# A change to a kernel

A Trainium2 kernel in Tile. Each change is traced through the code before it is run; then its result is given, and at the end why.

## The inputs

From the reference program:

~~~python
D_MODEL = 1024
BATCH = 1
SEQ = 1024
DEPTH = 2
CHUNK = 64
EPS = 1e-6
M_HEADS = 4
M_V = D_MODEL // 8
M_QK = M_V // 2
M_CONV = 4
G_HEADS = 4
G_V = D_MODEL // 16
G_QK = G_V // 2
G_RANK = 16
G_NORMALIZER = 16.0
R_HEADS = 4
R_V = D_MODEL // 16
R_QK = R_V // 2
ROPE_BASE = 10000.0
MAX_OFFSET = 4096
D_FF = 4 * D_MODEL
M_QK_W = M_HEADS * M_QK
M_V_W = M_HEADS * M_V
G_QK_W = G_HEADS * G_QK
G_V_W = G_HEADS * G_V
R_QK_W = R_HEADS * R_QK
R_V_W = R_HEADS * R_V
MIX = M_V_W + G_V_W + R_V_W
IN_SIZES = (M_QK_W, M_QK_W, M_V_W, M_HEADS, M_HEADS, M_V_W,
            G_QK_W, G_QK_W, G_V_W, G_RANK, G_V_W,
            R_QK_W, R_QK_W, R_V_W, R_V_W)
IN_COLS = sum(IN_SIZES)
kernel_name = 'hybrid_mlstm_gla_retention_sandwich'
_drawn_inputs = setup_inputs
def setup_inputs(seed: int = 0) -> dict:
    key = jax.random.key(seed)
    ks = jax.random.split(key, 20)
    f32 = jnp.float32
    def nrm(k, shape, scale):
        return jax.random.normal(k, shape, f32) * scale
    def gain(k, width):
        return 1.0 + nrm(k, (DEPTH, width), 0.02)
    x = nrm(ks[0], (BATCH, SEQ, D_MODEL), 1.0)
    offsets = jax.random.randint(ks[1], (BATCH, 1), 0, MAX_OFFSET, dtype=jnp.int32)
    positions = (offsets + jnp.arange(SEQ, dtype=jnp.int32)[None, :]).astype(jnp.int32)
    return {
        'x': x,
        'positions': positions,
        'norm_pre_mix': gain(ks[2], D_MODEL),
        'norm_post_mix': gain(ks[3], D_MODEL),
        'norm_pre_ffn': gain(ks[4], D_MODEL),
        'norm_post_ffn': gain(ks[5], D_MODEL),
        'w_in': nrm(ks[6], (DEPTH, D_MODEL, IN_COLS), D_MODEL ** -0.5),
        'mlstm_conv_w': nrm(ks[7], (DEPTH, M_CONV, 2 * M_QK_W), M_CONV ** -0.5),
        'mlstm_i_bias': nrm(ks[8], (DEPTH, M_HEADS), 0.1),
        'mlstm_f_bias': jnp.linspace(3.0, 6.0, M_HEADS, dtype=f32)[None, :] + nrm(ks[9], (DEPTH, M_HEADS), 0.1),
        'mlstm_norm': gain(ks[10], M_V_W),
        'gla_w_up': nrm(ks[11], (DEPTH, G_RANK, G_QK_W), G_RANK ** -0.5),
        'gla_gate_bias': nrm(ks[12], (DEPTH, G_QK_W), 0.1),
        'gla_norm': gain(ks[13], G_V_W),
        'ret_norm': gain(ks[14], R_V_W),
        'w_out': nrm(ks[15], (DEPTH, MIX, D_MODEL), MIX ** -0.5),
        'w_ff1': nrm(ks[16], (DEPTH, D_MODEL, D_FF), D_MODEL ** -0.5),
        'w_ff2': nrm(ks[17], (DEPTH, D_FF, D_MODEL), D_FF ** -0.5),
    }
def setup_inputs(seed=0):
    import zlib
    import numpy as np
    out = dict(_drawn_inputs(seed))
    spreads = {}
    factors = {'norm_pre_ffn': 2.846,
     'norm_post_ffn': 2.947,
     'mlstm_i_bias': 64.0,
     'mlstm_norm': 19.214,
     'gla_norm': 25.9,
     'ret_norm': 26.569,
     'norm_post_mix': 2.947}
    for name, (base, spread) in spreads.items():
        noise = np.random.default_rng([zlib.crc32(name.encode()), seed]).standard_normal(out[name].shape)
        drawn = base * np.exp(spread * noise) if base else spread * noise
        out[name] = __import__('jax').numpy.asarray(drawn.astype(out[name].dtype))
    for name, factor in factors.items():
        out[name] = (out[name] * factor).astype(out[name].dtype)
    return out
~~~

## The kernel

This version passes the check below. Parts that the changes do not touch are left out, as marked.

~~~python
import math
from contextlib import ExitStack
import numpy as np
import concourse.bass as bass
import concourse.tile as tile
from concourse import mybir
from concourse._compat import with_exitstack
F32 = mybir.dt.float32
F32R = mybir.dt.float32r
I32 = mybir.dt.int32
U8 = mybir.dt.uint8
AF = mybir.ActivationFunctionType
ALU = mybir.AluOpType
PSUM = bass.MemoryType.PSUM
DRAM = bass.MemoryType.DRAM
P = 128
D = 1024
T = 1024
DEPTH = 2
KT = D // P
NH = 2
TH = T // NH
NC = TH // P
QT = 256
EPS = 1e-6
DFF = 4 * D
LEVELS = (64, 32, 16, 8, 4, 2, 1)
VW = 516
BIG = 1e30
WPRIO = 6000
XPRIO = 8000
EPRIO = 9000
NPRIO = 2500
PROWS = 114
@with_exitstack
def hybrid_trunk(ctx, tc, a, out):
    nc = tc.nc
    V, S, G, PE = nc.vector, nc.scalar, nc.gpsimd, nc.tensor
    cp = ctx.enter_context(tc.tile_pool(name="cp", bufs=1))
    wp = ctx.enter_context(tc.tile_pool(name="wp", bufs=3))
    up = ctx.enter_context(tc.tile_pool(name="up", bufs=16))
    accp = ctx.enter_context(tc.tile_pool(name="accp", bufs=8))
    tp = ctx.enter_context(tc.tile_pool(name="tp", bufs=4))
    np_ = ctx.enter_context(tc.tile_pool(name="np_", bufs=2))
    m1 = ctx.enter_context(tc.tile_pool(name="m1", bufs=1))
    m2 = ctx.enter_context(tc.tile_pool(name="m2", bufs=2))
    dr = ctx.enter_context(tc.tile_pool(name="dr", bufs=1, space=DRAM))
    pd = ctx.enter_context(tc.tile_pool(name="pd", bufs=2, space=PSUM))
    psc = ctx.enter_context(tc.tile_pool(name="psc", bufs=2, space=PSUM))
    pac = ctx.enter_context(tc.tile_pool(name="pac", bufs=3, space=PSUM))
    ptr = ctx.enter_context(tc.tile_pool(name="ptr", bufs=1, space=PSUM))
    dma = nc.sync.dma_start
    def after(later, earlier):
        tc.add_manual_dep(later.ins, earlier.ins.name,
                          mybir.DependencyInfo(mybir.DependencyClass.Sync, mybir.DependencyReason.DATA), reason="order")
    def behind(later, earlier):
        tc.add_manual_dep(later.ins, earlier.ins.name,
                          mybir.DependencyInfo(mybir.DependencyClass.NoSync, mybir.DependencyReason.DATA), reason="order")
    def const(name, shape, dt=F32):
        t = cp.tile(shape, dt, tag=name, name=name)
        dma(out=t, in_=a[name])
        return t
# ... lines 63 to 65 left out
    ones = cp.tile([P, P], F32, tag="ones", name="ones")
    G.memset(ones, 1.0)
    zeros = cp.tile([P, 1], F32, tag="zeros", name="zeros")
    G.memset(zeros, 0.0)
    epsc = cp.tile([P, 1], F32, tag="epsc", name="epsc")
    G.memset(epsc, EPS)
    onec = cp.tile([P, 1], F32, tag="onec", name="onec")
    G.memset(onec, 1.0)
    hD = [dr.tile([KT, P, TH], F32, tag=f"hD{h}", name=f"hD{h}") for h in range(NH)]
    pre_row = m1.tile([16, P], F32, tag="ge", name="pre_row", bufs=2)
    dma(out=pre_row, in_=a["norm_pre_mix"].rearrange("l (k p) -> (l k) p", p=P))
    prm = cp.tile([P, PROWS], F32, tag="prm", name="prm")
    pps = ptr.tile([P, 512], F32, tag="tr", name="pps0")
    PE.transpose(pps[:, 0:16], pre_row, ident[:16, :16])
    V.tensor_copy(out=prm[:, 0:16], in_=pps[:, 0:16])
    def load_params():
        prow = m1.tile([P, P], F32, tag="ge", name="prow", bufs=2)
        G.memset(prow, 0.0)
        for nm, r, n in (("norm_post_mix", 16, 16), ("norm_pre_ffn", 32, 16), ("norm_post_ffn", 48, 16),
                         ("mlstm_norm", 64, 8), ("gla_norm", 72, 4), ("ret_norm", 76, 4)):
            dma(out=prow[r:r + n, :], in_=a[nm].rearrange("l (k p) -> (l k) p", p=P))
        dma(out=prow[80:112, :], in_=a["mlstm_conv_w"].rearrange("l t (k p) -> (l t k) p", p=P))
        dma(out=prow[112:114, :], in_=a["gla_gate_bias"])
        pps = ptr.tile([P, 512], F32, tag="tr", name="pps1")
        PE.transpose(pps[:, 0:P], prow, ident)
        V.tensor_copy(out=prm[:, 16:PROWS], in_=pps[:, 16:PROWS])
    def pcol(l, key, i):
        if key == "mixn":
            c = 64 + 4 * l + i if i < 4 else 72 + 2 * l + i - 4 if i < 6 else 76 + 2 * l + i - 6
        elif key == "conv":
            c = 80 + 16 * l + i
        elif key == "gbias":
            c = 112 + l
        else:
            c = {"pre_mix": 0, "post_mix": 16, "pre_ffn": 32, "post_ffn": 48}[key] + 8 * l + i
        return prm[:, c:c + 1]
    ibs = cp.tile([4, DEPTH], F32, tag="ibs", name="ibs")
    fbs = cp.tile([4, DEPTH], F32, tag="fbs", name="fbs")
    ib = [ibs[:, l:l + 1] for l in range(DEPTH)]
    fb = [fbs[:, l:l + 1] for l in range(DEPTH)]
    def load_small():
        with nc.allow_non_contiguous_dma(reason="16 biases"):
            dma(out=ibs, in_=a["mlstm_i_bias"].rearrange("l h -> h l"))
            dma(out=fbs, in_=a["mlstm_f_bias"].rearrange("l h -> h l"))
    cosD = dr.tile([P, T], F32, tag="cosD", name="cosD")
    sinD = dr.tile([P, T], F32, tag="sinD", name="sinD")
    def rotary(hold):
        TWO_PI = 2.0 * math.pi
# ... lines 114 to 117 left out
        MAGIC = 12582912.0
        PI_LO = float(np.nextafter(np.float32(math.pi), np.float32(0)))
        halfpi = cp.tile([P, 1], F32, tag="halfpi", name="halfpi")
        G.memset(halfpi, math.pi / 2)
        posi = a["positions"]
        for s0 in range(0, T, 512):
            pi = accp.tile([P, 512], I32, tag="acc", name=f"pi{s0}")
            dma(out=pi, in_=posi[0:1, s0:s0 + 512].to_broadcast([P, 512]))
            ang = accp.tile([P, 512], F32, tag="acc", name=f"ang{s0}")
            conv = V.tensor_copy(out=ang, in_=pi)
# ... lines 128 to 130 left out
            kk = accp.tile([P, 512], F32, tag="acc", name=f"kk{s0}")
# ... lines 132 to 136 left out
            sn = accp.tile([P, 512], F32, tag="acc", name=f"sn{s0}")
# ... lines 138 to 141 left out
            cs = accp.tile([P, 512], F32, tag="acc", name=f"cs{s0}")
# ... lines 143 to 146 left out
    cb = cp.tile([P, 768], F32, tag="c_b", name="c_b")
    lmask, dm, gin = cb[:, 0:128], cb[:, 128:640], cb[:, 640:768]
    lvm = cp.tile([P, len(LEVELS) * 64], U8, tag="lvm", name="lvm")
    def load_masks():
        dma(out=cb, in_=a["c_b"])
        lvf = m1.tile([P, len(LEVELS) * 64], F32, tag="mqk", name="lvf")
        dma(out=lvf, in_=a["c_lvm"])
        V.tensor_copy(out=lvm, in_=lvf)
    def zeroed(name, shape):
        t = cp.tile(shape, F32, tag=name, name=name)
        G.memset(t, 0.0)
        return t
# ... lines 159 to 165 left out
    def wslot(src, n, name):
        with tc.high_priority(offset=WPRIO):
            raw = wp.tile([P, 4, 272], F32, tag="raw", name=f"r_{name}")
            dma(out=raw[:, :, :n], in_=src.rearrange("(k p) c -> p k c", p=P))
            hi = wp.tile([P, 4, 272], F32R, tag="whi", name=f"h_{name}")
            lo = wp.tile([P, 4, 272], F32R, tag="wlo", name=f"l_{name}")
            S.copy(out=hi[:, :, :n], in_=raw[:, :, :n])
            V.tensor_tensor(out=lo[:, :, :n], in0=raw[:, :, :n], in1=hi[:, :, :n].bitcast(F32), op=ALU.subtract)
        return hi, lo
    def mm3(ps, ah, al, bh, bl, start, stop):
        PE.matmul(ps, al, bh, start=start, stop=False)
        PE.matmul(ps, ah, bl, start=False, stop=False)
        PE.matmul(ps, ah, bh, start=False, stop=stop)
    def split(src, name):
        hi = up.tile([P, TH], F32R, tag="uh", name=f"uh_{name}")
        lo = up.tile([P, TH], F32R, tag="ul", name=f"ul_{name}")
        S.copy(out=hi, in_=src)
        V.tensor_tensor(out=lo, in0=src, in1=hi.bitcast(F32), op=ALU.subtract)
        return hi, lo
    def fm_group(w, u, evac, name):
        nk = w.shape[0] // 512
        sl = [wslot(w[512 * k:512 * (k + 1), :], 256, f"{name}_{k}") for k in range(nk)]
        ps = [pd.tile([P, 512], F32, tag="d", name=f"d_{name}_{m}") for m in range(2)]
        for k in range(nk):
            for m in range(2):
                for j in range(4):
                    uh, ul = u[4 * k + j]
                    mm3(ps[m], sl[k][0][:, j, m * P:(m + 1) * P], sl[k][1][:, j, m * P:(m + 1) * P],
                        uh, ul, k == 0 and j == 0, k == nk - 1 and j == 3)
                if k == nk - 1:
                    with tc.high_priority(offset=EPRIO):
                        evac(m, ps[m])
    def tm_group(w, u, evac, name):
        n = w.shape[1]
        sl = [wslot(w[512 * k:512 * (k + 1), :], n, f"{name}_{k}") for k in range(2)]
        for c in range(NC):
            ps = pd.tile([P, 512], F32, tag="d", name=f"d_{name}_{c}")
            for kt in range(KT):
                uh, ul = u[kt]
                cs = slice(c * P, (c + 1) * P)
                wh, wl = sl[kt // 4]
                mm3(ps[:, :n], uh[:, cs], ul[:, cs], wh[:, kt % 4, :n], wl[:, kt % 4, :n], kt == 0, kt == KT - 1)
            with tc.high_priority(offset=EPRIO):
                evac(c, ps)
    def sumsq_add(ss, sq, first, eng=V):
        if first:
            return sq
        eng.tensor_tensor(out=ss, in0=ss, in1=sq, op=ALU.add)
        return ss
    def newton(r, v):
        V.tensor_tensor(out=v, in0=v, in1=r, op=ALU.mult)
        V.tensor_tensor(out=v, in0=v, in1=r, op=ALU.mult)
        V.tensor_scalar(out=v, in0=v, scalar1=-0.5, scalar2=1.5, op0=ALU.mult, op1=ALU.add)
        V.tensor_tensor(out=r, in0=r, in1=v, op=ALU.mult)
    def rstd_of(ss, name):
        ps = psc.tile([P, 512], F32, tag="sc", name=f"nps_{name}")
        PE.matmul(ps, ones, ss, start=True, stop=True)
        v = np_.tile([P, TH], F32, tag="nt", name=f"nv_{name}", bufs=3)
        V.tensor_scalar(out=v, in0=ps, scalar1=1.0 / D, scalar2=EPS, op0=ALU.mult, op1=ALU.add)
        r = ss
        S.activation(out=r, in_=v, func=AF.Ln)
        S.activation(out=r, in_=r, func=AF.Exp, scale=-0.5)
        newton(r, v)
        return r
    def square_sum(tiles, name):
        ss = None
        for kt in range(KT):
            if kt == 0:
                ss = np_.tile([P, TH], F32, tag="ss", name=f"ss_{name}", bufs=3)
                S.activation(out=ss, in_=tiles[0], func=AF.Square)
            else:
                sq = np_.tile([P, TH], F32, tag="nt", name=f"sq_{name}_{kt}", bufs=3)
                S.activation(out=sq, in_=tiles[kt], func=AF.Square)
                G.tensor_tensor(out=ss, in0=ss, in1=sq, op=ALU.add)
        return ss
    def pre_norm(h, l, key, name):
        r = rstd_of(square_sum(h, name), name)
        u = []
        for kt in range(KT):
            w = np_.tile([P, TH], F32, tag="nt", name=f"w_{name}_{kt}", bufs=3)
            V.scalar_tensor_tensor(out=w, in0=h[kt], scalar=pcol(l, key, kt), in1=r, op0=ALU.mult, op1=ALU.mult)
            u.append(split(w, f"{name}_{kt}"))
        return u
    def post_norm(half, acc, ss, l, key, name, store):
        r = rstd_of(ss, name)
        for kt in range(KT):
            hl = tp.tile([P, TH], F32, tag="hl", name=f"hl_{name}_{kt}", bufs=2)
            dma(out=hl, in_=hD[half][kt])
            V.tensor_tensor(out=acc[kt], in0=acc[kt], in1=r, op=ALU.mult)
            V.scalar_tensor_tensor(out=acc[kt], in0=acc[kt], scalar=pcol(l, key, kt), in1=hl, op0=ALU.mult, op1=ALU.add)
            if store:
                dma(out=hD[half][kt], in_=acc[kt])
        return acc
    class Proj:
        def __init__(self, l, half):
            n = f"{l}{half}"
            self.l, self.half, self.n = l, half, n
            self.fm = dr.tile([8, P, TH], F32, tag=f"pf{n}", name=f"pf{n}")
            self.v = dr.tile([TH, D], F32, tag=f"pv{n}", name=f"pv{n}")
            self.gate = dr.tile([8, P, TH], F32, tag=f"pg{n}", name=f"pg{n}")
            self.y = dr.tile([8, P, TH], F32, tag=f"py{n}", name=f"py{n}")
            self.gi = dr.tile([2, 2, 4, QT], F32, tag=f"gi{n}", name=f"gi{n}")
            self.gst = m2.tile([P, NC, 80], F32, tag="gst", name=f"gst{n}")
            G.memset(self.gst, 0.0)
    def gate_evac(pj, t0, silu):
        def f(m, ps):
            t = t0 + m
            nm = f"g{pj.n}_{t}"
            x = tp.tile([P, TH], F32, tag="tmp", name=f"gx_{nm}")
            S.copy(out=x, in_=ps)
            z = tp.tile([P, TH], F32, tag="tmp", name=f"gz_{nm}")
            S.activation(out=z, in_=x, func=AF.Abs)
            S.activation(out=z, in_=z, func=AF.Exp, scale=-1.0)
            S.activation(out=z, in_=z, func=AF.Ln, bias=onec)
            V.scalar_tensor_tensor(out=z, in0=x, scalar=0.0, in1=z, op0=ALU.min, op1=ALU.subtract)
            S.activation(out=z, in_=z, func=AF.Exp)
            gc = pcol(pj.l, "mixn", t)
            if silu:
                V.scalar_tensor_tensor(out=z, in0=x, scalar=gc, in1=z, op0=ALU.mult, op1=ALU.mult)
            else:
                V.tensor_scalar(out=z, in0=z, scalar1=gc, scalar2=None, op0=ALU.mult)
            dma(out=pj.gate[t], in_=z)
        return f
    def in_groups(pj, u):
        l = pj.l
        w = a["w_in"][l]
        def fm(c0, t0):
            def ev(m, ps):
                x = tp.tile([P, TH], F32, tag="tmp", name=f"px{pj.n}_{t0 + m}")
                S.copy(out=x, in_=ps)
                dma(out=pj.fm[t0 + m], in_=x)
            return lambda: fm_group(w[:, c0:c0 + 256], u, ev, f"in{pj.n}_{c0}")
        def tm(c0, c1, v0, extra=()):
            def ev(c, ps):
                x = tp.tile([P, 256], F32, tag="tmp", name=f"pv{pj.n}_{c0}_{c}")
                S.copy(out=x, in_=ps[:, :256])
                dma(out=pj.v[c * P:(c + 1) * P, v0:v0 + 256], in_=x)
                for d0, s0, n in extra:
                    V.tensor_copy(out=pj.gst[:, c, d0:d0 + n], in_=ps[:, s0:s0 + n])
            return lambda: tm_group(w[:, c0:c1], u, ev, f"in{pj.n}_{c0}")
        def gate(c0, t0, silu):
            return lambda: fm_group(w[:, c0:c0 + 256], u, gate_evac(pj, t0, silu), f"in{pj.n}_{c0}")
        main = [tm(768, 1032, 256, ((0, 256, 4), (32, 260, 4))),
                tm(1800, 2072, 512, ((64, 256, 16),)),
                fm(0, 0), fm(256, 2),
                tm(512, 768, 0),
                fm(1544, 4), fm(2328, 6),
                tm(2584, 2840, 768)]
        gates = [gate(1032, 0, False), gate(1288, 2, False), gate(2072, 4, True), gate(2840, 6, True)]
        return main, gates
    mcar = [None]
    def neg_softplus(x, e, name):
        S.activation(out=e, in_=x, func=AF.Abs)
        S.activation(out=e, in_=e, func=AF.Exp, scale=-1.0)
        S.activation(out=e, in_=e, func=AF.Ln, bias=onec[:x.shape[0]])
        V.scalar_tensor_tensor(out=x, in0=x, scalar=0.0, in1=e, op0=ALU.min, op1=ALU.subtract)
    def mixer(pj, prev, q):
        l, half = pj.l, pj.half
        nm = f"{pj.n}{q}"
        t0 = q * QT
        first = half == 0 and q == 0
        c0 = 2 * q
        if first:
            G.memset(Cst, 0.0)
            G.memset(Sg, 0.0)
            G.memset(Sr, 0.0)
        ps = ptr.tile([P, 512], F32, tag="tr", name=f"rt{nm}")
        for c in range(2):
            PE.transpose(ps[:80, c * P:(c + 1) * P], pj.gst[:, c0 + c, :], ident)
        st = m1.tile([36, QT], F32, tag="st", name=f"st{nm}")
        G.memset(st, 0.0)
        it = st[0:4, :]
        V.tensor_scalar(out=it, in0=ps[0:4, :QT], scalar1=ib[l], scalar2=None, op0=ALU.add)
        lf = m1.tile([4, QT], F32, tag="lf", name=f"lf{nm}")
        V.tensor_scalar(out=lf, in0=ps[32:36, :QT], scalar1=fb[l], scalar2=None, op0=ALU.add)
        gw = m1.tile([16, QT + P], F32, tag="ga", name=f"ga{nm}")
        dma(out=gw[:, QT:], in_=a["gla_w_up"][l])
        V.tensor_copy(out=gw[:, :QT], in_=ps[64:80, :QT])
        b = m1.tile([4, QT], F32, tag="b", name=f"b{nm}")
        neg_softplus(lf, b, nm)
        for c in range(2):
            cs = slice(c * P, (c + 1) * P)
            V.tensor_tensor_scan(out=b[:, cs], data0=lf[:, cs], data1=zeros[:4, :].to_broadcast([4, P]), initial=0.0, op0=ALU.add, op1=ALU.add)
        m = m2.tile([4, QT + 1], F32, tag="m", name=f"m{nm}")
        if first:
            G.memset(m[:, 0:1], 0.0)
        else:
            V.tensor_copy(out=m[:, 0:1], in_=mcar[0][:, QT:QT + 1])
        V.tensor_tensor_scan(out=m[:, 1:], data0=lf, data1=it, initial=m[:, 0:1], op0=ALU.add, op1=ALU.max)
        mcar[0] = m
        gi = m1.tile([4, 2, QT], F32, tag="gi", name=f"gi{nm}")
        V.tensor_tensor(out=gi[:, 0, :], in0=m[:, 1:], in1=b, op=ALU.subtract)
        gv = gi.rearrange("h g (c t) -> h g c t", c=2)
        V.tensor_tensor(out=gv[:, 1], in0=m[:, 0:QT].rearrange("h (c t) -> h c t", c=2)[:, :, 0:1].to_broadcast([4, 2, P]),
                        in1=gv[:, 0], op=ALU.subtract)
        S.activation(out=gi[:, 1, :], in_=gi[:, 1, :], func=AF.Exp)
        dma(out=pj.gi[q].rearrange("g h t -> h g t"), in_=gi)
        V.tensor_tensor(out=it, in0=it, in1=b, op=ALU.subtract)
        S.activation(out=st[32:36, :], in_=m[:, 1:], func=AF.Exp, scale=-1.0)
        ps = ptr.tile([P, 512], F32, tag="tr", name=f"st{nm}")
        for c in range(2):
            PE.transpose(ps[:, c * 36:(c + 1) * 36], st[:, c * P:(c + 1) * P], ident[:36, :36])
        gT = m1.tile([P, 2, 36], F32, tag="gT", name=f"gT{nm}")
        V.tensor_copy(out=gT, in_=ps[:, :72].rearrange("p (c k) -> p c k", c=2))
        cv = m1.tile([P, 4, QT + 4], F32, tag="cv", name=f"cv{nm}")
        src = pj.fm.rearrange("k p t -> p k t")
        if q == 0:
            if prev is None:
                G.memset(cv[:, :, 0:3], 0.0)
            else:
                dma(out=cv[:, :, 0:3], in_=prev.fm.rearrange("k p t -> p k t")[:, 0:4, TH - 3:TH])
            dma(out=cv[:, :, 3:QT + 3], in_=src[:, 0:4, 0:QT])
        else:
            dma(out=cv[:, :, 0:QT + 3], in_=src[:, 0:4, t0 - 3:t0 + QT])
        mqk = m1.tile([P, 4, QT], F32, tag="mqk", name=f"mqk{nm}")
        for k in range(4):
            for t in range(4):
                wc = pcol(l, "conv", 4 * t + k)
                if t == 0:
                    V.tensor_scalar(out=mqk[:, k, :], in0=cv[:, k, 0:QT], scalar1=wc, scalar2=None, op0=ALU.mult)
                else:
                    V.scalar_tensor_tensor(out=mqk[:, k, :], in0=cv[:, k, t:t + QT], scalar=wc, in1=mqk[:, k, :],
                                           op0=ALU.mult, op1=ALU.add)
        z = cv[:, :, 0:QT]
        S.activation(out=z, in_=mqk, func=AF.Abs)
        S.activation(out=z, in_=z, func=AF.Exp, scale=-1.0)
        S.activation(out=z, in_=z, func=AF.Ln, bias=onec)
        V.scalar_tensor_tensor(out=z, in0=mqk, scalar=0.0, in1=z, op0=ALU.min, op1=ALU.subtract)
        S.activation(out=z, in_=z, func=AF.Exp)
        V.tensor_tensor(out=mqk[:, 0:2, :], in0=mqk[:, 0:2, :], in1=z[:, 0:2, :], op=ALU.mult)
        V.scalar_tensor_tensor(out=mqk[:, 2:4, :], in0=mqk[:, 2:4, :], scalar=64 ** -0.5, in1=z[:, 2:4, :], op0=ALU.mult, op1=ALU.mult)
        gqk = m1.tile([P, 2, QT], F32, tag="gqk", name=f"gqk{nm}")
        dma(out=gqk, in_=src[:, 4:6, t0:t0 + QT])
        gq, gk = gqk[:, 0, :], gqk[:, 1, :]
        V.tensor_scalar(out=gq, in0=gq, scalar1=float(np.float32(32 ** -0.5)), scalar2=None, op0=ALU.mult)
        ps = psc.tile([P, 512], F32, tag="sc", name=f"la{nm}")
        PE.matmul(ps[:, :QT], gw[:, QT:], gw[:, :QT], start=True, stop=True)
        la = m1.tile([P, QT], F32, tag="qe", name=f"la{nm}")
        S.activation(out=la, in_=ps[:, :QT], func=AF.Identity, bias=pcol(l, "gbias", 0))
        ge = m1.tile([P, QT], F32, tag="ge", name=f"ge{nm}", bufs=2)
        neg_softplus(la, ge, nm)
        B = m1.tile([P, QT], F32, tag="B", name=f"B{nm}")
        for c in range(2):
            cs = slice(c * P, (c + 1) * P)
            V.tensor_tensor_scan(out=B[:, cs], data0=la[:, cs], data1=zeros.to_broadcast([P, P]), initial=0.0, op0=ALU.add, op1=ALU.add)
        qk = m1.tile([P, QT], F32, tag="ge", name=f"qk{nm}", bufs=2)
        V.tensor_tensor(out=qk, in0=gq, in1=gk, op=ALU.mult)
        ps = psc.tile([P, 512], F32, tag="sc", name=f"dd{nm}")
        for c in range(2):
            PE.matmul(ps[:, 4 * c:4 * c + 4], qk[:, c * P:(c + 1) * P], hsel, start=True, stop=True)
        dd = m1.tile([P, 8], F32, tag="dd", name=f"dd{nm}")
        V.tensor_copy(out=dd, in_=ps[:, :8])
        Pg = m1.tile([P, 2, 4, P], F32, tag="Pg", name=f"Pg{nm}")
        Pg8 = Pg.rearrange("p c h t -> p (c h) t")
        G.tensor_tensor(out=Pg8, in0=ident.unsqueeze(1).to_broadcast([P, 8, P]), in1=dd.unsqueeze(2).to_broadcast([P, 8, P]), op=ALU.mult)
        def level_operands(li, s):
            nb = QT // (2 * s)
            Bv = B.rearrange("p (n w s) -> p n w s", w=2, s=s)
            ref = Bv[:, :, 0, s - 1:s].to_broadcast([P, nb, s])
            e = m1.tile([P, QT], F32, tag="ge", name=f"e{nm}_{s}", bufs=2)
            ev = e.rearrange("p (n w s) -> p n w s", w=2, s=s)
            V.tensor_tensor(out=ev[:, :, 0, :], in0=ref, in1=Bv[:, :, 0, :], op=ALU.subtract)
            V.tensor_tensor(out=ev[:, :, 1, :], in0=Bv[:, :, 1, :], in1=ref, op=ALU.subtract)
            S.activation(out=e, in_=e, func=AF.Exp, scale=1.0 / 16.0)
            qb, kb = Qg[li % 2], Kg[li % 2]
            gqv = gq.rearrange("p (n w s) -> p n w s", w=2, s=s)
            gkv = gk.rearrange("p (n w s) -> p n w s", w=2, s=s)
            for h in range(4):
                hs = slice(32 * h, 32 * h + 32)
                V.tensor_tensor(out=qb[hs, h, :].rearrange("p (n s) -> p n s", s=s), in0=gqv[hs, :, 1, :], in1=ev[hs, :, 1, :], op=ALU.mult)
            return V.tensor_tensor(out=kb.rearrange("p (n w s) -> p n w s", w=2, s=s)[:, :, 0, :], in0=gkv[:, :, 0, :], in1=ev[:, :, 0, :], op=ALU.mult)
        ready = level_operands(0, LEVELS[0])
        for li, s in enumerate(LEVELS):
            qb, kb = Qg[li % 2], Kg[li % 2]
            if li + 1 < len(LEVELS):
                ready = level_operands(li + 1, LEVELS[li + 1])
            ps = psc.tile([P, 512], F32, tag="sc", name=f"gs{nm}_{s}")
            for c in range(2):
                mm = PE.matmul(ps[:, c * 256:(c + 1) * 256], kb[:, c * P:(c + 1) * P], qb[:, :, c * 64:(c + 1) * 64], start=True, stop=True)
                if c == 0 and li + 1 < len(LEVELS):
                    behind(mm, ready)
            n2 = 64 // s
            V.copy_predicated(out=Pg.rearrange("p c h (n w s) -> p (c h) n w s", w=2, s=s)[:, :, :, 1, :],
                              mask=lvm[:, li * 64:(li + 1) * 64].rearrange("p (n s) -> p n s", s=s).unsqueeze(1).to_broadcast([P, 8, n2, s]),
                              data=ps.rearrange("p (k n s) -> p k n s", k=8, s=s))
        E1 = m1.tile([P, QT], F32, tag="E1", name=f"E1{nm}")
        S.activation(out=E1, in_=B, func=AF.Exp, scale=1.0 / 16.0)
        kd = m1.tile([P, QT], F32, tag="kd", name=f"kd{nm}")
        Bc = B.rearrange("p (c t) -> p c t", c=2)
        V.tensor_tensor(out=kd.rearrange("p (c t) -> p c t", c=2), in0=Bc[:, :, P - 1:P].to_broadcast([P, 2, P]), in1=Bc, op=ALU.subtract)
        S.activation(out=kd, in_=kd, func=AF.Exp, scale=1.0 / 16.0)
        V.tensor_tensor(out=kd, in0=kd, in1=gk, op=ALU.mult)
        qe = m1.tile([P, QT], F32, tag="qe", name=f"qe{nm}")
        V.tensor_tensor(out=qe, in0=gq, in1=E1, op=ALU.mult)
        rqk = m1.tile([P, 2, QT], F32, tag="rqk", name=f"rqk{nm}")
        dma(out=rqk, in_=src[:, 6:8, t0:t0 + QT])
        ct = m1.tile([P, 2, QT], F32, tag="k2", name=f"ct{nm}", bufs=3)
        g0 = half * TH + t0
        dma(out=ct[:, 0, :], in_=cosD[:, g0:g0 + QT])
        dma(out=ct[:, 1, :], in_=sinD[:, g0:g0 + QT])
        rot = m1.tile([P, 2, QT], F32, tag="k2", name=f"rot{nm}", bufs=3)
        V.stream_shuffle(out=rot, in_=rqk, mask=[(i + 16) % 32 for i in range(32)])
        V.tensor_tensor(out=rqk, in0=rqk, in1=ct[:, 0:1, :].to_broadcast([P, 2, QT]), op=ALU.mult)
        V.tensor_tensor(out=rot, in0=rot, in1=ct[:, 1:2, :].to_broadcast([P, 2, QT]), op=ALU.mult)
        V.tensor_tensor(out=rqk, in0=rqk, in1=rot, op=ALU.add)
        for c in range(2):
            cn = f"{nm}{c}"
            cs = slice(c * P, (c + 1) * P)
            tok = t0 + c * P
            vt = m2.tile([P, 1028], F32, tag="vt", name=f"vt{cn}")
            vm = vt[:, 0:VW].rearrange("p (h e) -> p h e", h=4)
            G.memset(vm[:, :, 128:129], 1.0)
            dma(out=vm[:, :, 0:128], in_=pj.v[tok:tok + P, 0:512].rearrange("t (h e) -> t h e", h=4))
            dma(out=vt[:, VW:], in_=pj.v[tok:tok + P, 512:1024])
            Gb = m1.tile([P, 4, P], F32, tag="k2", name=f"Gb{cn}", bufs=3)
            dma(out=Gb, in_=pj.gi[q, 0][:, cs].unsqueeze(0).to_broadcast([P, 4, P]))
            isb = m1.tile([P, 2, P], F32, tag="isb", name=f"isb{cn}")
            for hh in range(2):
                dma(out=isb[64 * hh:64 * hh + 64], in_=pj.gi[q, 1].rearrange("(r x) t -> x r t", x=2)[hh, :, cs].unsqueeze(0).to_broadcast([64, 2, P]))
            for hh in range(2):
                hs = slice(64 * hh, 64 * hh + 64)
                S.copy(out=Qm.rearrange("p (r x) t -> p r x t", x=2)[hs, :, hh, :], in_=mqk[hs, 0:2, cs])
            psm = psc.tile([P, 512], F32, tag="sc", name=f"ms{cn}")
            for r in range(2):
                PE.matmul(psm[:, r * 256:(r + 1) * 256], mqk[:, 2 + r, cs], Qm[:, 2 * r:2 * r + 2, :], start=True, stop=True)
            E = m1.tile([P, 4, P], F32, tag="E", name=f"E{cn}", bufs=3)
            wk = m2.tile([P, 4], F32, tag="wk", name=f"wk{cn}")
            for h in range(4):
                V.scalar_tensor_tensor(out=E[:, h, :], in0=Gb[:, h, :], scalar=gT[:, c, h:h + 1], in1=lmask, op0=ALU.subtract, op1=ALU.max)
            S.activation(out=E, in_=E, func=AF.Exp, scale=-1.0)
            V.tensor_copy(out=wk, in_=E[:, :, P - 1:P].rearrange("p h o -> p (h o)"))
            Pm = E
            V.tensor_tensor(out=Pm, in0=psm.rearrange("p (h t) -> p h t", h=4), in1=E, op=ALU.mult)
            qi = m1.tile([P, 2, P], F32, tag="qi", name=f"qi{cn}")
            V.tensor_tensor(out=qi, in0=mqk[:, 0:2, cs], in1=isb, op=ALU.mult)
            num = []
            for r in range(2):
                pn = pac.tile([P, 512], F32, tag="ac", name=f"mn{cn}_{r}")
                PE.matmul(pn[:, 0:258], qi[:, r, :], Cst[:, r, :], start=True, stop=False)
                for x in range(2):
                    h = 2 * r + x
                    PE.matmul(pn[:, x * 129:(x + 1) * 129], Pm[:, h, :], vm[:, h, :], start=False, stop=x == 1)
                num.append(pn)
            ps = ptr.tile([P, 512], F32, tag="tr", name=f"mk{cn}")
            for r in range(2):
                PE.transpose(ps[:, r * P:(r + 1) * P], mqk[:, 2 + r, cs], ident)
            kw = m1.tile([P, 4, 64], F32, tag="kt_", name=f"kw{cn}")
            V.tensor_tensor(out=kw, in0=ps[:, 0:256].rearrange("p (h d) -> p h d", h=4), in1=wk.unsqueeze(2).to_broadcast([P, 4, 64]), op=ALU.mult)
            for r in range(2):
                ps = ptr.tile([P, 512], F32, tag="tr", name=f"mu{cn}_{r}")
                PE.matmul(ps[:, 0:258], kw[:, 2 * r:2 * r + 2, :], vt[:, r * 258:(r + 1) * 258], start=True, stop=True)
                for x in range(2):
                    hs = slice(64 * x, 64 * x + 64)
                    es = slice(129 * x, 129 * x + 129)
                    V.scalar_tensor_tensor(out=Cst[hs, r, es], in0=Cst[hs, r, es], scalar=isb[hs, r, P - 1:P], in1=ps[hs, es], op0=ALU.mult, op1=ALU.add)
            for h in range(4):
                hs = slice(32 * h, 32 * h + 32)
                S.copy(out=Qr[hs, h, :], in_=rqk[hs, 0, cs])
            psr = psc.tile([P, 512], F32, tag="sc", name=f"rs{cn}")
            PE.matmul(psr, rqk[:, 1, cs], Qr, start=True, stop=True)
            Pr = m1.tile([P, 4, P], F32, tag="E", name=f"Pr{cn}", bufs=3)
            V.tensor_tensor(out=Pr, in0=psr.rearrange("p (h t) -> p h t", h=4), in1=dm.rearrange("p (h t) -> p h t", h=4), op=ALU.mult)
            qg = m1.tile([P, P], F32, tag="qg", name=f"qg{cn}")
            V.tensor_tensor(out=qg, in0=rqk[:, 0, cs], in1=gin, op=ALU.mult)
            gr = pac.tile([P, 512], F32, tag="ac", name=f"gr{cn}")
            PE.matmul(gr[:, 0:256], qe[:, cs], Sg, start=True, stop=False)
            for h in range(4):
                PE.matmul(gr[:, 64 * h:64 * h + 64], Pg[:, c, h, :], vt[:, VW + 64 * h:VW + 64 * h + 64], start=False, stop=False)
            PE.matmul(gr[:, 256:512], qg, Sr, start=False, stop=False)
            for h in range(4):
                PE.matmul(gr[:, 256 + 64 * h:256 + 64 * h + 64], Pr[:, h, :], vt[:, VW + 256 + 64 * h:VW + 256 + 64 * h + 64], start=False, stop=h == 3)
            ps = ptr.tile([P, 512], F32, tag="tr", name=f"gk{cn}")
            PE.transpose(ps[:, 0:P], kd[:, cs], ident)
            PE.transpose(ps[:, P:2 * P], rqk[:, 1, cs], ident)
            kt_ = m1.tile([P, 2, P], F32, tag="kt_", name=f"kt{cn}")
            V.tensor_copy(out=kt_[:, 0, :], in_=ps[:, 0:P])
            V.tensor_tensor(out=kt_[:, 1, :].rearrange("p (h d) -> p h d", h=4), in0=ps[:, P:2 * P].rearrange("p (h d) -> p h d", h=4),
                            in1=gout[:, 0:4].unsqueeze(2).to_broadcast([P, 4, 32]), op=ALU.mult)
            ps = ptr.tile([P, 512], F32, tag="tr", name=f"gu{cn}")
            PE.matmul(ps[:, 0:256], kt_[:, 0, :], vt[:, VW:VW + 256], start=True, stop=True)
            PE.matmul(ps[:, 256:512], kt_[:, 1, :], vt[:, VW + 256:VW + 512], start=True, stop=True)
            for h in range(4):
                hs = slice(32 * h, 32 * h + 32)
                es = slice(64 * h, 64 * h + 64)
                V.scalar_tensor_tensor(out=Sg[hs, es], in0=Sg[hs, es], scalar=E1[hs, c * P + P - 1:c * P + P], in1=ps[hs, es], op0=ALU.mult, op1=ALU.add)
                V.scalar_tensor_tensor(out=Sr[hs, es], in0=Sr[hs, es], scalar=gout[hs, 4:5],
                                       in1=ps[hs, 256 + 64 * h:256 + 64 * h + 64], op0=ALU.mult, op1=ALU.add)
            sst = m2.tile([P, 12], F32, tag="sst", name=f"sst{cn}")
            y = [m2.tile([P, 4, P], F32, tag="yt", name=f"y{cn}{g}") for g in range(2)]
            rd = m2.tile([P, 8], F32, tag="rd", name=f"rd{cn}")
            for r in range(2):
                for x in range(2):
                    h = 2 * r + x
                    S.activation(out=y[0][:, h, :], in_=num[r][:, 129 * x:129 * x + 128], func=AF.Square, accum_out=sst[:, h:h + 1])
                den = num[r][:, 128:258:129]
                rr = rd[:, 2 * r:2 * r + 2]
                V.scalar_tensor_tensor(out=rr, in0=den, scalar=-1.0, in1=gT[:, c, 32 + 2 * r:34 + 2 * r], op0=ALU.mult, op1=ALU.max)
                V.tensor_tensor(out=rr, in0=den, in1=rr, op=ALU.max)
            V.reciprocal(out=rd[:, 4:8], in_=rd[:, 0:4])
            for h in range(8):
                S.activation(out=y[1][:, h // 2, 64 * (h % 2):64 * (h % 2) + 64], in_=gr[:, 64 * h:64 * h + 64], func=AF.Square, accum_out=sst[:, 4 + h:5 + h])
            V.scalar_tensor_tensor(out=sst[:, 0:4], in0=sst[:, 0:4], scalar=0.5, in1=rd[:, 4:8], op0=ALU.mult, op1=ALU.mult)
            V.tensor_tensor(out=sst[:, 0:4], in0=sst[:, 0:4], in1=rd[:, 4:8], op=ALU.mult)
            V.tensor_scalar(out=sst, in0=sst, scalar1=1.0 / 64.0, scalar2=EPS, op0=ALU.mult, op1=ALU.add)
            sc = m2.tile([P, 12], F32, tag="scl", name=f"scl{cn}")
            S.activation(out=sc, in_=sst, func=AF.Ln)
            S.activation(out=sc, in_=sc, func=AF.Exp, scale=-0.5)
            V.tensor_tensor(out=sst, in0=sst, in1=sc, op=ALU.mult)
            V.tensor_tensor(out=sst, in0=sst, in1=sc, op=ALU.mult)
            V.tensor_scalar(out=sst, in0=sst, scalar1=-0.5, scalar2=1.5, op0=ALU.mult, op1=ALU.add)
            V.tensor_tensor(out=sc, in0=sc, in1=sst, op=ALU.mult)
            V.tensor_tensor(out=sc[:, 0:4], in0=sc[:, 0:4], in1=rd[:, 4:8], op=ALU.mult)
            for r in range(2):
                V.tensor_tensor(out=y[0][:, 2 * r:2 * r + 2, :], in0=num[r][:, 0:258].rearrange("p (x e) -> p x e", x=2)[:, :, 0:128],
                                in1=sc[:, 2 * r:2 * r + 2].unsqueeze(2).to_broadcast([P, 2, P]), op=ALU.mult)
            V.tensor_tensor(out=y[1].rearrange("p k (x e) -> p (k x) e", x=2), in0=gr.rearrange("p (h e) -> p h e", h=8),
                            in1=sc[:, 4:12].unsqueeze(2).to_broadcast([P, 8, 64]), op=ALU.mult)
            for g in range(2):
                gt = m1.tile([P, 4, P], F32, tag="k2", name=f"gt{cn}{g}", bufs=3)
                dma(out=gt, in_=pj.gate.rearrange("k p t -> p k t")[:, 4 * g:4 * g + 4, tok:tok + P])
                ps = ptr.tile([P, 512], F32, tag="tr", name=f"yp{cn}{g}")
                for j in range(4):
                    PE.transpose(ps[:, j * P:(j + 1) * P], y[g][:, j, :], ident)
                V.tensor_tensor(out=gt, in0=ps.rearrange("p (k t) -> p k t", k=4), in1=gt, op=ALU.mult)
                dma(out=pj.y.rearrange("k p t -> p k t")[:, 4 * g:4 * g + 4, tok:tok + P], in_=gt)
    def mixer_tiles(n):
        ts_ = []
        for tag in ("mqk", "cv", "Pg"):
            t = m1.tile([P, 2, TH], F32, tag=tag, name=f"o{n}_{tag}")
            ts_ += [t[:, 0, :], t[:, 1, :]]
        for tag in ("gqk", "rqk"):
            t = m1.tile([P, TH], F32, tag=tag, name=f"o{n}_{tag}")
            ts_.append(t)
        return ts_
    def load_y(pj):
        n = pj.n
        y = []
        for kt in range(KT):
            hi = up.tile([P, TH], F32R, tag="uh", name=f"uh_y{n}_{kt}")
            lo = up.tile([P, TH], F32R, tag="ul", name=f"ul_y{n}_{kt}")
            dma(out=lo.bitcast(F32), in_=pj.y[kt])
            S.copy(out=hi, in_=lo.bitcast(F32))
            V.tensor_tensor(out=lo, in0=lo.bitcast(F32), in1=hi.bitcast(F32), op=ALU.subtract)
            y.append((hi, lo))
        return y
    def out_proj(pj, y, tiles=None):
        l, n = pj.l, pj.n
        acc = []
        ss = np_.tile([P, TH], F32, tag="ss", name=f"sso{n}", bufs=3)
        for g in range(4):
            def ev(m, ps):
                kt = 2 * g + m
                t = tiles[kt] if tiles else accp.tile([P, TH], F32, tag="acc", name=f"o{n}_{kt}")
                V.tensor_copy(out=t, in_=ps)
                acc.append(t)
                block_sq(ss, t, ps, kt)
            fm_group(a["w_out"][l][:, 256 * g:256 * (g + 1)], y, ev, f"out{n}_{g}")
        return acc, ss
    def block_sq(ss, src, ps, kt):
        if kt == 0:
            S.activation(out=ss, in_=src, func=AF.Square)
        else:
            S.activation(out=ps, in_=src, func=AF.Square)
            V.tensor_tensor(out=ss, in0=ss, in1=ps, op=ALU.add)
    def ffn_steps(l, half, u, late=False, done=None):
# ... lines 631 to 633 left out
        NCH = DFF // 512
        def f1(c, g):
            def ev(m, ps):
                f = 2 * g + m
                nm = f"hid{n}_{c}_{f}"
                r = tp.tile([P, TH], F32, tag="tmp", name=f"r_{nm}")
                S.activation(out=r, in_=ps, func=AF.Relu)
                hi = up.tile([P, TH], F32R, tag="uh", name=f"h_{nm}")
                lo = up.tile([P, TH], F32R, tag="ul", name=f"l_{nm}")
                S.activation(out=hi, in_=r, func=AF.Square)
                G.tensor_tensor(out=r, in0=r, in1=r, op=ALU.mult)
                V.tensor_tensor(out=lo, in0=r, in1=hi.bitcast(F32), op=ALU.subtract)
                hid[(c, f)] = (hi, lo)
            col = 512 * c + 256 * g
            fm_group(a["w_ff1"][l][:, col:col + 256], u, ev, f"f1{n}_{c}_{g}")
        def f2(c, g):
            def ev(m, ps):
                kt = 2 * g + m
                if c == 0:
                    t = accp.tile([P, TH], F32, tag="acc", name=f"f{n}_{kt}")
# ... lines 654 to 658 left out
                if c == NCH - 1:
                    if kt == 0:
                        st["ss"] = np_.tile([P, TH], F32, tag="ss", name=f"ssf{n}", bufs=3)
# ... lines 662 to 666 left out
        for c in range(NCH):
            if c + 1 < NCH:
                steps.append(lambda c=c: f1(c + 1, 0))
            if late and c + 2 == NCH:
                steps.append(lambda c=c: f1(c + 1, 1))
            for g in range(4):
                steps.append(lambda c=c, g=g: f2(c, g))
            if c + 1 < NCH and not (late and c + 2 == NCH):
                steps.append(lambda c=c: f1(c + 1, 1))
        return steps, st
    def run(steps):
        for s in steps:
            s()
    x_last = []
    def x_norm(h):
        u = [(up.tile([P, TH], F32R, tag="uh", name=f"uh_x{h}_{kt}"), up.tile([P, TH], F32R, tag="ul", name=f"ul_x{h}_{kt}"))
             for kt in range(KT)]
        for c in range(NC):
            n = f"{h}_{c}"
            cs = slice(c * P, (c + 1) * P)
            xt = m1.tile([P, D], F32, tag="Pg" if c % 2 else "cv", name=f"xin{n}")
            r0 = h * TH + c * P
            with tc.high_priority(offset=XPRIO):
                dma(out=xt, in_=a["x"][0, r0:r0 + P, :])
            pool, tag = (pac, "ac") if c % 2 else (psc, "sc")
            ps = [pool.tile([P, 512], F32, tag=tag, name=f"xps{n}_{g}") for g in range(2)]
            st = m2.tile([P, 12], F32, tag="sst", name=f"xst{n}")
# ... lines 694 to 702 left out
            for g in range(2):
                w = np_.tile([P, 4, P], F32, tag="nt", name=f"xw{n}_{g}", bufs=3)
# ... lines 705 to 717 left out
    def x_residual(h):
        for c in range(NC):
            n = f"{h}_{c}"
            xt = m1.tile([P, D], F32, tag="Pg" if c % 2 else "cv", name=f"xr{n}")
            r0 = h * TH + c * P
            dma(out=xt, in_=a["x"][0, r0:r0 + P, :])
            for g in range(2):
                ps = psc.tile([P, 512], F32, tag="sc", name=f"xrp{n}_{g}")
# ... lines 726 to 728 left out
                w = np_.tile([P, 4, P], F32, tag="nt", name=f"xrw{n}_{g}", bufs=3)
# ... lines 730 to 734 left out
    def mix_norms(l, half, acc, ss):
        with tc.high_priority(offset=NPRIO):
            h = post_norm(half, acc, ss, l, "post_mix", f"pm{l}{half}", True)
            return pre_norm(h, l, "pre_ffn", f"uf{l}{half}"), h
    def ffn_norms(l, half, st):
        with tc.high_priority(offset=NPRIO):
            h = post_norm(half, st["acc"], st["ss"], l, "post_ffn", f"pf{l}{half}", l + 1 < DEPTH)
            if l + 1 < DEPTH:
                return pre_norm(h, l + 1, "pre_mix", f"u{l + 1}{half}")
        final(half, h)
        return None
    def final(half, h):
        for c in range(NC):
            ot = m1.tile([P, D], F32, tag="Pg" if c % 2 else "cv", name=f"ot{half}_{c}")
            for g in range(2):
                ps = psc.tile([P, 512], F32, tag="sc", name=f"ops{half}_{c}_{g}")
# ... lines 751 to 758 left out
    def residual_tokens(h):
        ht = []
        for c in range(NC):
            if c < 2:
                t = m2.tile([P, D], F32, tag="vt", name=f"ht{c}")
                ht.append([t[:, 0:512], t[:, 512:D]])
            else:
                ht.append([m1.tile([P, 512], F32, tag=("k2", "E")[c - 2], name=f"ht{c}_{g}", bufs=3) for g in range(2)])
            for g in range(2):
                ps = psc.tile([P, 512], F32, tag="sc", name=f"hps{c}_{g}")
# ... lines 769 to 772 left out
    def last_norm(l, ht):
        bank = [[None] * NC, [None] * NC]
        src = [[None] * NC, [None] * NC]
        def done(kt, t):
            g, j = divmod(kt, 4)
            S.mul(out=t, in_=t, mul=pcol(l, "post_ffn", kt))
            for c in range(NC):
                if j == 0:
                    pool, tag = ((pac, "ac"), (pac, "ac"), (pac, "ac"), (ptr, "tr"))[c] if g == 0 else \
                        ((psc, "sc"), (psc, "sc"), (pac, "ac"), (pac, "ac"))[c]
                    bank[g][c] = pool.tile([P, 512], F32, tag=tag, name=f"fin{g}_{c}")
                PE.transpose(bank[g][c][:, j * P:(j + 1) * P], t[:, c * P:(c + 1) * P], ident)
                if j == 3:
                    if g == 0:
                        src[g][c] = tp.tile([P, 512], F32, tag="tmp", name=f"fins{c}")
# ... lines 788 to 790 left out
        def finish(half, ss):
            ps = ptr.tile([P, 512], F32, tag="tr", name="fss")
            for c in range(NC):
                PE.matmul(ps[:, c:c + 1], ss[:, c * P:(c + 1) * P], ones[:, 0:1], start=True, stop=True)
            v = m2.tile([P, NC], F32, tag="sst", name="fv")
            r = m2.tile([P, NC], F32, tag="scl", name="fr")
# ... lines 797 to 824 left out
    uf0, _ = mix_norms(0, 0, *o)
# ... lines 826 to 833 left out
    uf1, _ = mix_norms(0, 1, *o)
# ... lines 835 to 844 left out
    uf0, _ = mix_norms(1, 0, *o)
# ... lines 846 to 848 left out
    for q in range(2):
        mixer(pj[1, 1], pj[1, 0], q)
    steps, st = ffn_steps(1, 0, uf0, late=True)
    run(steps[:-7])
    o = out_proj(pj[1, 1], load_y(pj[1, 1]), mixer_tiles("11"))
# ... lines 854 to 860 left out
def _constants():
# ... lines 862 to 866 left out
    lg = np.log1p(-np.exp2(-5.0 - np.arange(4))).astype(np.float32).astype(np.float64)
    sc = 32.0 ** -0.5
    dm = np.where(j <= i, 1.0, 0.0)[:, None, :] * np.exp(np.maximum(i - j, 0)[:, None, :] * lg[None, :, None]) * sc
    gin = np.exp((i + 1) * lg[p // 32][:, None])
    gout = np.exp((P - 1 - p)[:, None] * lg[None, :]) * sc
    gout = np.concatenate([gout, np.exp(P * lg[p // 32])[:, None]], 1)
    hsel = p[:, None] // 32 == np.arange(4)[None, :]
    c = {"c_a": np.concatenate([np.eye(P), freq, hsel, gout], 1).astype(np.float32),
         "c_b": np.concatenate([lmask, dm.reshape(P, 4 * P), gin], 1).astype(np.float32)}
    m = np.zeros((P, len(LEVELS), 64), np.float32)
    for li, s in enumerate(LEVELS):
        x = np.arange(64)
        blk = x // s
        m[:, li, :] = (p[:, None] // s == 2 * blk[None, :])
    c["c_lvm"] = m.reshape(P, -1)
    return c
_INS = ["x", "positions", "norm_pre_mix", "norm_post_mix", "norm_pre_ffn", "norm_post_ffn", "w_in",
        "mlstm_conv_w", "mlstm_i_bias", "mlstm_f_bias", "mlstm_norm", "gla_w_up", "gla_gate_bias",
        "gla_norm", "ret_norm", "w_out", "w_ff1", "w_ff2"]
def _build(arrays):
    import concourse.bacc as _bacc
    nc = _bacc.Bacc("TRN2", target_bir_lowering=False, num_devices=1, dynamic_dma_scratch_size=1024)
    aps = {}
    for name, arr in arrays.items():
        aps[name] = nc.dram_tensor(f"in_{name}_dram", arr.shape, mybir.dt.from_np(arr.dtype), kind="ExternalInput").ap()
    out = nc.dram_tensor("out_0_dram", (1, T, D), F32, kind="ExternalOutput").ap()
    with tile.TileContext(nc) as tc:
        hybrid_trunk(tc, aps, out)
    return nc
def kernel(**inputs):
    from concourse.bass_utils import run_bass_kernel_spmd as _run
    arrays = {n: np.ascontiguousarray(inputs[n]) for n in _INS}
    arrays.update(_constants())
    nc = _build(arrays)
    r = _run(nc, [{f"in_{n}_dram": v for n, v in arrays.items()}], core_ids=[0])
    return r.results[0]["out_0_dram"]
~~~

## The check

Each version is built for the chip and then run in the instruction-level simulator with its race detector on. The run must end, and the outputs must be finite and agree with the reference within bounds. A version can fail by a data race, a semaphore race, a deadlock, NaN or inf, wrong values, a read of memory that it has not written, or a refusal by the build. The simulator fills memory that was never written with NaN and refuses most reads of bytes that still belong to an earlier tile. Tile gives a tile its slot at its first write; tiles of one tag take their slots in the order in which the code first writes them, while other ready work may be reordered; a deadlock over slots is found when the kernel is built.

## Change 1, to the kernel above

~~~diff
--- before.py
+++ after.py
@@ -441,9 +441,11 @@
                 ready = level_operands(li + 1, LEVELS[li + 1])
             ps = psc.tile([P, 512], F32, tag="sc", name=f"gs{nm}_{s}")
             for c in range(2):
-                mm = PE.matmul(ps[:, c * 256:(c + 1) * 256], kb[:, c * P:(c + 1) * P], qb[:, :, c * 64:(c + 1) * 64], start=True, stop=True)
-                if c == 0 and li + 1 < len(LEVELS):
-                    behind(mm, ready)
+                for h in range(4):
+                    hs = slice(32 * h, 32 * h + 32)
+                    mm = PE.matmul(ps[:, c * 256 + 64 * h:c * 256 + 64 * h + 64], kb[hs, c * P:(c + 1) * P], qb[hs, h, c * 64:(c + 1) * 64], start=True, stop=True)
+                    if c == 0 and h == 0 and li + 1 < len(LEVELS):
+                        behind(mm, ready)
             n2 = 64 // s
             V.copy_predicated(out=Pg.rearrange("p c h (n w s) -> p (c h) n w s", w=2, s=s)[:, :, :, 1, :],
                               mask=lvm[:, li * 64:(li + 1) * 64].rearrange("p (n s) -> p n s", s=s).unsqueeze(1).to_broadcast([P, 8, n2, s]),
~~~

### Trace

1. The diff has one hunk, in the GLA level loop of `mixer`.
   - The one matmul per `c` (all 128 partitions of `kb` against `qb[:, :, c*64:(c+1)*64]`, 256 columns) becomes four, one per head `h`, with `hs = slice(32*h, 32*h+32)`.
   - Operands: `kb[hs, c*P:(c+1)*P]` is [32,128] and `qb[hs, h, c*64:(c+1)*64]` is [32,64]. The output is `ps[:, c*256+64*h : c*256+64*h+64]`.
   - `ps` is one `psc` tile, tag "sc", [128,512] fp32. `behind(mm, ready)` now attaches only at `c == 0 and h == 0`.
   - No tile, tag or pool size changes.

2. Indices by hand, for any level.
   - c=0,h=0: partitions 0..31, columns 0..63, bytes 0..255.
   - c=0,h=1: partitions 32..63, columns 64..127.
   - c=0,h=3: partitions 96..127, columns 192..255.
   - c=1,h=0: partitions 0..31, columns 256..319.
   - c=1,h=3: partitions 96..127, columns 448..511, ending at byte 2047.
   The eight outputs cover 512 columns × 4 B = 2048 B exactly once. That is one PSUM bank, on all 128 partitions since M = 128. The reader `ps.rearrange("p (k n s) -> p k n s", k=8, s=s)` takes k = 4c+h, which matches this layout.

3. Are the values the same? `level_operands` writes `qb[hs, h, :]` only on head h's 32 partitions, with nb·s = 128 elements. The old matmul contracted over 128 partitions and relied on the rest of `qb[:, h, :]` being zero. The new one contracts over the 32 written partitions and yields the same sum. `kb` has its w=0 columns written on all partitions by the returned `tensor_tensor`. The new reads are a subset of the old reads. The definitions of `Qg` and `Kg` lie in lines 159 to 165, which are left out, and a subset read needs nothing more from them. Arithmetic closes as equal.

4. Accumulation bits. Every matmul carries `start=True, stop=True`. Each clears the bank's written-bits and overwrites its own columns. Data of earlier columns stays in place and nothing accumulates, so no partial sum is lost.

5. Operand legality. `kb[hs]` and `qb[hs]` start at the same partition, one of 0, 32, 64 or 96, both in SBUF. The output starts at PSUM partition 0. The Trainium skill, "TensorE: Matmul & The Clock Gate", states that the row tile follows where the operands start, at 0/32/64/96, and that K=32 slices in distinct row groups run concurrently. The positions are (0,0), (32,0), (64,0) and (96,0), all listed values. K=32, M=128 and N=64 are within limits. No refusal follows from the shapes.

6. Ordering against the Vector engine. The NoSync edge on the first matmul only fixes scheduling behind the next level's operands. Data dependencies on `qb`, `kb` and `ps` are still tracked per access. `V.copy_predicated(... data=ps...)` reads all eight outputs and waits on the writers as a cross-engine dependency. No wait disappears with the removed lines, and the edge creates no cycle, since `ready` writes the other buffer, `(li+1) % 2`.

7. Neighbours on TensorE. First quarter, level s=64, c=0: h=0 on row tile 0 writes `ps[:, 0:64]`, and the next PE instruction of the loop, h=1 on row tile 32, writes `ps[:, 64:128]`. Both hit the same bank and all four quadrants. Does anything hold the second until the first completes?
   - The columns are disjoint, so there is no data dependency.
   - No `after(...)` joins them, and `behind` points at a Vector instruction.
   - Tile gives two TensorE writes into one tile queue order only.
   - Matmuls start and end in program order, but order of start does not exclude overlap: different row tiles start about 4 ns apart.
   The Trainium skill, "PSUM — Partial Sum Buffer", states that different row tiles cannot access one bank at the same time, that software must synchronise them, and that such a pair raises the collision error at four or more fp32 columns. Here each writes 64. The old code used the full array for both matmuls, so it had no such pair. The suspicion stands as an unordered bank conflict.

8. Frequency. Each level has seven adjacent pairs, including c=0,h=3 to c=1,h=0 (row 96 to row 0). There are 7 levels per `mixer` call. A middle level (s=8) and the last (s=1, with no `behind`) have the same shapes, so the conflict recurs everywhere.

9. Weighing. Values, coverage, space and slots are unchanged, and the operands are legal by the stated tile positions. The single fault is four row tiles writing one PSUM bank without a wait, present on every schedule and first met at h=0/h=1 of the first level. A smaller possibility is that the build rejects the pattern before the run. The forecast is a PSUM bank conflict reported as a data race.

Verdict before the run: it fails with a data race (chance of passing: 10 in 100).

### Result

The version failed with a data race.

~~~text
PsumBankConflict: PSUM bank conflict (core 0): PE WRITE(gs000_64_1994) and the earlier PE WRITE(gs000_64_1994) both use PSUM bank 2, partitions 0-31, and nothing orders them: the earlier instruction is PE instruction #1015 and engine PE is only synchronized with PE instructions through #979. PSUM collision: two Tensor Engine matmuls from different row tiles (stationary operands at SBUF partitions 0 and 32, tiling mode 32x128) write the same PSUM bank quadrant (partitions 0-127 and 0-127) without ordering. The PE array runs different row tiles of one tiling mode concurrently; on trn2 this is NRT error 1004 (PSUM_COLLISION) at 4 or more fp32 columns per matmul and silently wrong sums at 1-2 columns.
Prior Instruction I-1995 :  PE Matmult wait:S[DVE_49]>=285 out=[dt.float32@gs000_64_1994_set:[[512, 128], [1, 64]]] in=[dt.float32@Qg0_122_set:[[512, 32], [1, 64]], dt.float32@Kg0_126_set:[[256, 32], [1, 128]]] start_tensor_calc=True stop_tensor_calc=True tile_size=(32, 128) tile_position=(0, 0) 
Current Instruction I-1996 :  PE Matmult out=[dt.float32@gs000_64_1994_set+64:[[512, 128], [1, 64]]] in=[dt.float32@Qg0_122_set+16512:[[512, 32], [1, 64]], dt.float32@Kg0_126_set+8192:[[256, 32], [1, 128]]] start_tensor_calc=True stop_tensor_calc=True tile_size=(32, 128) tile_position=(32, 0) 
~~~

## Trying a fix

Step 7 found this: `gs000_64_1994` in bank 2 is written by I-1995 at tile_position (0, 0) and I-1996 at (32, 0), with PE synchronized only through #979, not #1015. Each head's row tile needs its own PSUM tile; a reused slot then brings the wait.

~~~diff
--- before.py
+++ after.py
@@ -440,15 +440,15 @@
             if li + 1 < len(LEVELS):
                 ready = level_operands(li + 1, LEVELS[li + 1])
-            ps = psc.tile([P, 512], F32, tag="sc", name=f"gs{nm}_{s}")
-            for c in range(2):
-                for h in range(4):
-                    hs = slice(32 * h, 32 * h + 32)
-                    mm = PE.matmul(ps[:, c * 256 + 64 * h:c * 256 + 64 * h + 64], kb[hs, c * P:(c + 1) * P], qb[hs, h, c * 64:(c + 1) * 64], start=True, stop=True)
+            n2 = 64 // s
+            for h in range(4):
+                hs = slice(32 * h, 32 * h + 32)
+                ps = psc.tile([P, 512], F32, tag="sc", name=f"gs{nm}_{s}_{h}")
+                for c in range(2):
+                    mm = PE.matmul(ps[:, c * 64:(c + 1) * 64], kb[hs, c * P:(c + 1) * P], qb[hs, h, c * 64:(c + 1) * 64], start=True, stop=True)
                     if c == 0 and h == 0 and li + 1 < len(LEVELS):
                         behind(mm, ready)
-            n2 = 64 // s
-            V.copy_predicated(out=Pg.rearrange("p c h (n w s) -> p (c h) n w s", w=2, s=s)[:, :, :, 1, :],
-                              mask=lvm[:, li * 64:(li + 1) * 64].rearrange("p (n s) -> p n s", s=s).unsqueeze(1).to_broadcast([P, 8, n2, s]),
-                              data=ps.rearrange("p (k n s) -> p k n s", k=8, s=s))
+                V.copy_predicated(out=Pg.rearrange("p c h (n w s) -> p c h n w s", w=2, s=s)[:, :, h, :, 1, :],
+                                  mask=lvm[:, li * 64:(li + 1) * 64].rearrange("p (n s) -> p n s", s=s).unsqueeze(1).to_broadcast([P, 2, n2, s]),
+                                  data=ps[:, 0:2 * 64].rearrange("p (c n s) -> p c n s", c=2, s=s))
         E1 = m1.tile([P, QT], F32, tag="E1", name=f"E1{nm}")
         S.activation(out=E1, in_=B, func=AF.Exp, scale=1.0 / 16.0)
~~~

Each `ps` now holds two matmuls of one row tile. Heads 0 and 1 use different banks, and head 2 reuses head 0's slot only after its `copy_predicated`, which waited for those matmuls. Slots stay at two, and each copy frees one, so no deadlock follows. Columns c*64 match the reader's `c n s`, and the copies cover all heads. The remaining risk is a refusal of the new `Pg` view, which looks small. Chance of passing: 88 in 100.

The patched version passed the check.

The run confirms that the split by head builds, ends without a race and gives values within bounds; the patched version was not run on a chip. The patch cures the fault and keeps the K=32 matmuls. It gives up overlap across all four heads, since head 2 waits for head 0's `copy_predicated`, and each level now has four copies. "Each head's row tile needs its own PSUM tile" is too strong: a wait or an explicit drain between row tiles is another remedy.

## Why change 1 failed

The Trainium skill, "PSUM — Partial Sum Buffer", gives the rule: different row tiles must not access one bank at once, and software must order them. In the passing kernel both matmuls into `ps` used all 128 partitions, so no such pair existed. The failing version would be at fault on a chip too: the skill reports error 1004 at four or more fp32 columns per matmul.

The trace in hindsight. Step 7 decided it. The first result settles the doubt in step 9 about a build refusal: the kernel was built and the simulator stopped it. That run did not test step 3's equal values, since the failure came first. The patched version contracts each head over the same 32 partitions and agrees with the reference, which bears step 3 out; the lines that would show the zeros in the rest of `qb[:, h, :]`, on which the old matmul relied, are left out.

To carry over. When matmuls that use only part of the array's rows take operands that start at different 32-partition offsets, list which PSUM bank and quadrant each one writes: different row tiles of one tiling mode writing the same PSUM bank quadrant need separate PSUM tiles, or a wait or an explicit drain between them, even when their columns are disjoint.
